# A change to a kernel

A Trainium2 kernel in Tile. Each change is traced through the code before it is run; then its result is given, and at the end why.

## The inputs

From the reference program:

~~~python
D_MODEL = 1024
BATCH = 1
SEQ = 2048
DEPTH = 1
HEAD_DIM = 64
SB_HEADS = 8
SB_WIDTH = SB_HEADS * HEAD_DIM
DIFF_HEADS = 4
DIFF_QK_WIDTH = DIFF_HEADS * 2 * HEAD_DIM
DIFF_V_DIM = 2 * HEAD_DIM
DIFF_WIDTH = DIFF_HEADS * DIFF_V_DIM
BLOCK_Q = 128
NORM_EPS = 1e-6
SPLIT_SIZES = (SB_WIDTH, SB_WIDTH, SB_WIDTH, SB_WIDTH,
               DIFF_QK_WIDTH, DIFF_QK_WIDTH, DIFF_WIDTH, DIFF_WIDTH,
               D_MODEL, D_MODEL)
IN_COLS = sum(SPLIT_SIZES)
kernel_name = "stickbreak_diffattn_gated_hybrid"
_drawn_inputs = setup_inputs
def setup_inputs(seed: int = 0) -> dict:
    key = jax.random.key(seed)
    ks = jax.random.split(key, 14)
    f32 = jnp.float32
    nrm = lambda k, shape, s: jax.random.normal(k, shape, f32) * s
    return {
        "x": nrm(ks[0], (BATCH, SEQ, D_MODEL), 1.0),
        "pre_norm_g": 1.0 + nrm(ks[1], (DEPTH, D_MODEL), 0.02),
        "w_in": nrm(ks[2], (DEPTH, D_MODEL, IN_COLS), D_MODEL ** -0.5),
        "b_gate": nrm(ks[3], (DEPTH, 2 * D_MODEL), 0.02),
        "lambda_q1": nrm(ks[4], (DEPTH, HEAD_DIM), 0.1),
        "lambda_k1": nrm(ks[5], (DEPTH, HEAD_DIM), 0.1),
        "lambda_q2": nrm(ks[6], (DEPTH, HEAD_DIM), 0.1),
        "lambda_k2": nrm(ks[7], (DEPTH, HEAD_DIM), 0.1),
        "subln_g": 1.0 + nrm(ks[8], (DEPTH, DIFF_V_DIM), 0.02),
        "w_o_sb": nrm(ks[9], (DEPTH, SB_WIDTH, D_MODEL), SB_WIDTH ** -0.5),
        "w_o_diff": nrm(ks[10], (DEPTH, DIFF_WIDTH, D_MODEL), DIFF_WIDTH ** -0.5),
        "w_out": nrm(ks[11], (DEPTH, D_MODEL, D_MODEL), D_MODEL ** -0.5),
        "post_norm_g": 1.0 + nrm(ks[12], (DEPTH, D_MODEL), 0.02),
    }
def setup_inputs(seed=0):
    import zlib
    import numpy as np
    out = dict(_drawn_inputs(seed))
    spreads = {}
    factors = {'b_gate': 8.0,
     'lambda_k1': 3.14,
     'lambda_q2': 3.304,
     'subln_g': 4.951,
     'post_norm_g': 4.086}
    for name, (base, spread) in spreads.items():
        noise = np.random.default_rng([zlib.crc32(name.encode()), seed]).standard_normal(out[name].shape)
        drawn = base * np.exp(spread * noise) if base else spread * noise
        out[name] = __import__('jax').numpy.asarray(drawn.astype(out[name].dtype))
    for name, factor in factors.items():
        out[name] = (out[name] * factor).astype(out[name].dtype)
    return out
~~~

## The kernel

This version passes the check below.

~~~python
from contextlib import ExitStack
import concourse.bass as bass
import concourse.tile as tile
from concourse import mybir
from concourse.masks import make_identity
from concourse._compat import with_exitstack
F32 = mybir.dt.float32
F32R = mybir.dt.float32r
BF16 = mybir.dt.bfloat16
I32 = mybir.dt.int32
AF = mybir.ActivationFunctionType
ALU = mybir.AluOpType
AX = mybir.AxisListType
PSUM = bass.MemoryType.PSUM
DRAM = bass.MemoryType.DRAM
P = 128
S = 2048
DM = 1024
NC = DM // P
HALF = 1024
CH = 512
CQ = 256
NPAIR = 4
NDIFF = 4
EPS = 1e-6
LATER = 50
LATER_AV = 200
LEAD = 1
SIDES = ((2, 2, 2, 2, 2, 2, 2, 6), (2, 2, 2, 2, 2, 2, 2, 6))
SCALE = 0.125
LAMBDA_INIT = 0.2
SLOPES = [2.0 ** (-8.0 * (h + 1) / NDIFF) for h in range(NDIFF)]
BIG = 1e30
OFF = dict(sb_q=0, sb_k=512, sb_v=1024, sb_z=1536, df_q=2048, df_k=2560, df_v=3072, df_z=3584, g=4096)
def key_chunks(L):
    out, c = [], 0
    while L - c > 0:
        rest = L - c
        w = min(CH, rest)
        if CH < rest < CH + 256:
            w = rest - 256
        out.append((c, w))
        c += w
    return out
@with_exitstack
def hybrid_layer(ctx: ExitStack, tc: tile.TileContext, x, pre_g, w_in, b_gate, lq1, lk1, lq2, lk2, subln_g, w_o_sb, w_o_df, w_out, post_g, out):
    nc = tc.nc
    x2, out2, w2 = x[0], out[0], w_in[0]
    const = ctx.enter_context(tc.tile_pool(name="const", bufs=1))
    dram = ctx.enter_context(tc.tile_pool(name="dram", bufs=1, space=DRAM))
    hpool = ctx.enter_context(tc.tile_pool(name="hpool", bufs=2))
    small = ctx.enter_context(tc.tile_pool(name="small", bufs=4))
    psS = ctx.enter_context(tc.tile_pool(name="psS", bufs=3, space=PSUM))
    psT = ctx.enter_context(tc.tile_pool(name="psT", bufs=2, space=PSUM))
    psO = ctx.enter_context(tc.tile_pool(name="psO", bufs=1, space=PSUM))
    psP = ctx.enter_context(tc.tile_pool(name="psP", bufs=2, space=PSUM))
    ident = const.tile([P, P], F32, name="ident")
    make_identity(nc, ident)
    identb = const.tile([P, P], BF16, name="identb")
    nc.vector.tensor_copy(identb, ident)
    maskb = const.tile([P, P], BF16, name="maskb")
    nc.gpsimd.memset(maskb, 0.0)
    nc.gpsimd.affine_select(maskb, maskb, pattern=[[-1, P]], compare_op=ALU.is_gt, fill=-BIG, base=0, channel_multiplier=1)
    tc.cur_priority += 1000
    gpre = const.tile([P, NC], F32, name="gpre")
    bg = const.tile([P, 16], F32, name="bg")
    sg08 = const.tile([P, 1], F32, name="sg08")
    with nc.allow_non_contiguous_dma(reason="small vectors"):
        with tc.high_priority():
            nc.sync.dma_start(gpre, pre_g[0].rearrange("(c p) -> p c", p=P))
        nc.sync.dma_start(bg, b_gate[0].rearrange("(c p) -> p c", p=P))
        nc.sync.dma_start(sg08, subln_g[0].rearrange("(p o) -> p o", o=1))
    nc.vector.tensor_scalar_mul(sg08, sg08, 1.0 - LAMBDA_INIT)
    lv = const.tile([P, 4, 64], F32, name="lv")
    for i, a in enumerate((lq1, lk1, lq2, lk2)):
        nc.sync.dma_start(lv[:, i, :], a.to_broadcast((P, 64)))
    ls = const.tile([P, 8], F32, name="ls")
    lscr = const.tile([P, 64], F32, name="lscr")
    for i in range(2):
        nc.vector.tensor_tensor_reduce(lscr, lv[:, 2 * i, :], lv[:, 2 * i + 1, :], scale=1.0, scalar=0.0, op0=ALU.mult, op1=ALU.add, accum_out=ls[:, i:i + 1])
    nc.scalar.activation(ls[:, 2:4], ls[:, 0:2], AF.Sigmoid)
    nc.scalar.activation(ls[:, 4:6], ls[:, 0:2], AF.Sigmoid, scale=-1.0)
    nc.vector.reciprocal(ls[:, 4:6], ls[:, 4:6])
    nc.vector.tensor_mul(ls[:, 2:4], ls[:, 2:4], ls[:, 4:6])
    neglam = const.tile([P, 1], F32, name="neglam")
    nc.vector.tensor_sub(neglam, ls[:, 3:4], ls[:, 2:3])
    nc.vector.tensor_scalar_add(neglam, neglam, -LAMBDA_INIT)
    tc.cur_priority -= 1000
    k_dram = [dram.tile([P, HALF], F32R, name=f"k_dram{i}") for i in range(16)]
    v_dram = [dram.tile([P, 8, P], F32R, name=f"v_dram{i}") for i in range(8)]
    vd_dram = [dram.tile([P, 8, 2 * P], F32R, name=f"vd_dram{i}") for i in range(NDIFF)]
    zb_dram = [dram.tile([P, S], F32, name=f"zb_dram{i}") for i in range(NPAIR)]
    z_dram = [dram.tile([P, S], F32, name=f"z_dram{i}") for i in range(NDIFF)]
    g_dram = [dram.tile([P, S], F32, name=f"g_dram{i}") for i in range(16)]
    uh_dram = [dram.tile([P, S], F32R, name=f"uh_dram{i}") for i in range(8)]
    ul_dram = [dram.tile([P, S], F32R, name=f"ul_dram{i}") for i in range(8)]
    vcarry = const.tile([P, NPAIR], F32, name="vcarry")
    nc.vector.memset(vcarry, 0.0)
    def rsqrt(v, n, name):
        y = small.tile([P, 8], I32, name=f"{name}_y", tag="rs_y")[:, :n]
        t = small.tile([P, 8], F32, name=f"{name}_t", tag="rs_t")[:, :n]
        nc.vector.tensor_scalar(y, v.bitcast(I32), 1, None, ALU.logical_shift_right)
        nc.vector.tensor_scalar(y, y, -1.0, 1597463007.0, ALU.mult, ALU.add)
        yf = y.bitcast(F32)
        for _ in range(4):
            nc.vector.tensor_mul(t, yf, yf)
            nc.vector.scalar_tensor_tensor(t, t, -0.5, v, ALU.mult, ALU.mult)
            nc.vector.scalar_tensor_tensor(yf, t, 1.5, yf, ALU.add, ALU.mult)
        return yf
    class lane:
        def __init__(self, off):
            self.off = off
        def __enter__(self):
            tc.cur_priority = tc.cur_priority + self.off
        def __exit__(self, *e):
            tc.cur_priority = tc.cur_priority - self.off
    def copy(dst, src):
        nc.sync.dma_start(dst.bitcast(F32), src.bitcast(F32))
    def split_w(src, hi, lo, name):
        raw = wpool.tile(list(hi.shape), F32, name=name, tag="raw")
        nc.sync.dma_start(raw, src)
        nc.gpsimd.tensor_scalar(hi, raw, 1.0, 0.0, ALU.mult, ALU.add)
        nc.vector.tensor_sub(lo, raw, hi.bitcast(F32))
    def load_w(col, name):
        hi = wpool.tile([P, 8, P], F32R, name=f"{name}_hi", tag="w_hi")
        lo = wpool.tile([P, 8, P], F32R, name=f"{name}_lo", tag="w_lo")
        src = w2[:, col:col + P].rearrange("(c p) n -> p c n", p=P)
        for k in range(2):
            cs = slice(4 * k, 4 * k + 4)
            split_w(src[:, cs, :], hi[:, cs, :], lo[:, cs, :], f"{name}_raw{k}")
        return hi, lo
    def mm3(ps, w, r, cs):
        n, last = 0, 3 * len(cs) - 1
        for c in cs:
            for a, b in ((w[0], r[0]), (w[0], r[1]), (w[1], r[0])):
                nc.tensor.matmul(ps, a[:, c, :], b[:, c, :], start=n == 0, stop=n == last)
                n += 1
    BUFS = {"K": 3, "V": 3, "Q": 8, "row": 4, "Th": 2, "Tl": 2, "vt": 1, "dv": 1, "zs": 3, "u": 2, "o": 1}
    apool = None
    def T(shape, dt, name, tag):
        return apool.tile(shape, dt, name=name, tag=tag, bufs=BUFS[tag])
    hT = {}
    def build_h(hf, gl):
        t0 = hf * HALF + gl * CH
        ss = small.tile([P, 8], F32, name=f"xss_{hf}_{gl}", tag="xss")
        xs = []
        sqs = [T([P, CH], F32, f"xsq_{hf}_{gl}_{m}", ("vt", "dv")[m]) for m in range(2)]
        for r2 in range(2):
            xt = T([P, 2, DM], F32, f"x_{hf}_{gl}_{r2}", "K" if gl and r2 else "V")
            for k in range(2):
                r = 2 * r2 + k
                nc.sync.dma_start(xt[:, k, :], x2[t0 + r * P:t0 + (r + 1) * P, :])
                for m in range(2):
                    nc.scalar.activation(sqs[m], xt[:, k, m * CH:(m + 1) * CH], AF.Square, accum_out=ss[:, 4 * m + r:4 * m + r + 1])
                xs.append(xt[:, k, :])
        v = small.tile([P, 4], F32, name=f"xv_{hf}_{gl}", tag="xv")
        nc.vector.tensor_add(v, ss[:, 0:4], ss[:, 4:8])
        nc.vector.tensor_scalar(v, v, 1.0 / DM, EPS, ALU.mult, ALU.add)
        rstd = rsqrt(v, 4, f"xr_{hf}_{gl}")
        for r in range(4):
            nc.vector.tensor_scalar_mul(xs[r], xs[r], rstd[:, r:r + 1])
        hh = hpool.tile([P, NC, CH], F32R, name=f"hh_{hf}_{gl}", tag="hh")
        hl = hpool.tile([P, NC, CH], F32R, name=f"hl_{hf}_{gl}", tag="hl")
        for c in range(NC):
            pool, tag = ((psP, "pj"), (psS, "S"))[c % 2]
            ps = pool.tile([P, CH], F32, name=f"hps_{hf}_{gl}_{c}", tag=tag)
            with lane(LATER):
                for r in range(4):
                    nc.tensor.transpose(ps[:, r * P:(r + 1) * P], xs[r][:, c * P:(c + 1) * P], ident)
            nc.scalar.activation(hh[:, c, :], ps, AF.Copy, scale=gpre[:, c:c + 1])
            nc.vector.scalar_tensor_tensor(hl[:, c, :], ps, gpre[:, c:c + 1], hh[:, c, :].bitcast(F32), ALU.mult, ALU.subtract)
        hT[hf, gl] = (hh, hl)
    def proj_ps(w, hf, gl, name):
        ps = psP.tile([P, CH], F32, name=name, tag="pj")
        with lane(LATER):
            mm3(ps, w, hT[hf, gl], range(NC))
        return ps
    def proj_k(st, col, hf, idx, name):
        w = load_w(col, f"{name}_w")
        ka = T([P, S], F32R, f"{name}_a", "K")
        kb = T([P, S], F32R, f"{name}_b", "K")
        st["K"] = ka, kb
        if hf:
            copy(ka[:, :HALF], k_dram[idx])
            copy(kb[:, :HALF], k_dram[idx + 1])
        for gl in range(2):
            ps = proj_ps(w, hf, gl, f"{name}_ps{gl}")
            cs = slice(hf * HALF + gl * CH, hf * HALF + (gl + 1) * CH)
            nc.scalar.activation(ka[0:64, cs], ps[0:64], AF.Copy)
            nc.vector.tensor_sub(ka[64:128, cs], ps[0:64], ka[0:64, cs].bitcast(F32))
            nc.scalar.activation(kb[64:128, cs], ps[64:128], AF.Copy)
            nc.vector.tensor_sub(kb[0:64, cs], ps[64:128], kb[64:128, cs].bitcast(F32))
            yield
        if not hf:
            copy(k_dram[idx], ka[:, :HALF])
            copy(k_dram[idx + 1], kb[:, :HALF])
    def proj_q(st, col, hf, scale, name):
        w = load_w(col, f"{name}_w")
        q = st["Q"] = [[None, None], [None, None]]
        for gl in range(2):
            ps = proj_ps(w, hf, gl, f"{name}_ps{gl}")
            q1s = [T([P, CH], F32R, f"{name}_1_{gl}_{hd}", "Q") for hd in range(2)]
            q2 = T([P, CH], F32R, f"{name}_2_{gl}", "Q")
            for hd in range(2):
                own, other = (slice(0, 64), slice(64, 128)) if hd == 0 else (slice(64, 128), slice(0, 64))
                q1 = q1s[hd]
                nc.scalar.activation(q1[own], ps[own], AF.Copy, scale=scale)
                if scale == 1.0:
                    nc.vector.tensor_sub(q2[own], ps[own], q1[own].bitcast(F32))
                else:
                    nc.vector.scalar_tensor_tensor(q2[own], ps[own], scale, q1[own].bitcast(F32), ALU.mult, ALU.subtract)
                copy(q1[other], q1[own])
                q[hd][gl] = (q1, q2[own])
            yield
    def proj_z(hf, gl, w, name):
        ps = proj_ps(w, hf, gl, name)
        sg = T([P, CH], F32, f"{name}_sg", "dv")
        nc.scalar.activation(sg, ps, AF.Sigmoid)
        zs = T([P, CH], F32, f"{name}_zs", "zs")
        nc.vector.tensor_mul(zs, ps, sg)
        return zs
    def side(hf):
        def z(d):
            w = load_w(OFF["df_z"] + d * P, f"zd{hf}{d}_w")
            for gl in range(2):
                t0 = hf * HALF + gl * CH
                zs = proj_z(hf, gl, w, f"zd{hf}{d}{gl}")
                nc.sync.dma_start(z_dram[d][:, t0:t0 + CH], zs)
                yield
        def g(k):
            w = load_w(OFF["g"] + k * P, f"g{hf}{k}_w")
            for gl in range(2):
                t0 = hf * HALF + gl * CH
                ps = proj_ps(w, hf, gl, f"g{hf}{k}{gl}")
                zs = T([P, CH], F32, f"g{hf}{k}{gl}_s", "zs")
                nc.scalar.activation(zs, ps, AF.Identity, bias=bg[:, k:k + 1])
                nc.sync.dma_start(g_dram[k][:, t0:t0 + CH], zs)
                yield
        return [z(d) for d in range(NDIFF)] + [g(k) for k in range(16)]
    def sb_project(p, hf):
        n = f"s{hf}{p}"
        st = {}
        def v():
            w = load_w(OFF["sb_v"] + p * P, f"{n}v_w")
            V = st["V"] = [T([P, 16, P], F32R, f"{n}v_{hd}", "V") for hd in range(2)]
            if hf:
                for hd in range(2):
                    copy(V[hd][:, 0:8, :], v_dram[2 * p + hd])
            for gl in range(2):
                ps = proj_ps(w, hf, gl, f"{n}v_ps{gl}")
                vt = T([P, CH], F32, f"{n}vt{gl}", "vt")
                nc.scalar.activation(vt, ps, AF.Copy)
                dv = T([P, CH], F32, f"{n}dv{gl}", "dv")
                nc.vector.tensor_sub(dv[:, 0:1], vcarry[:, p:p + 1], vt[:, 0:1])
                nc.vector.tensor_sub(dv[:, 1:], vt[:, 0:CH - 1], vt[:, 1:])
                nc.vector.tensor_copy(vcarry[:, p:p + 1], vt[:, CH - 1:])
                pt = psP.tile([P, 4, P], F32, name=f"{n}vps{gl}", tag="pj")
                with lane(LATER):
                    for b in range(4):
                        nc.tensor.transpose(pt[:, b, :], dv[:, b * P:(b + 1) * P], ident)
                b0 = hf * 8 + gl * 4
                for hd in range(2):
                    hi, lo = (slice(0, 64), slice(64, 128)) if hd == 0 else (slice(64, 128), slice(0, 64))
                    src = pt[:, :, hd * 64:(hd + 1) * 64]
                    nc.scalar.activation(V[hd][:, b0:b0 + 4, hi], src, AF.Copy)
                    nc.vector.tensor_sub(V[hd][:, b0:b0 + 4, lo], src, V[hd][:, b0:b0 + 4, hi].bitcast(F32))
                yield
            if not hf:
                for hd in range(2):
                    copy(v_dram[2 * p + hd], V[hd][:, 0:8, :])
        def z():
            w = load_w(OFF["sb_z"] + p * P, f"{n}z_w")
            for gl in range(2):
                t0 = hf * HALF + gl * CH
                zs = proj_z(hf, gl, w, f"{n}z{gl}")
                nc.sync.dma_start(zb_dram[p][:, t0:t0 + CH], zs)
                yield
        return [proj_q(st, OFF["sb_q"] + p * P, hf, 1.0, f"{n}q"), proj_k(st, OFF["sb_k"] + p * P, hf, 2 * p, f"{n}k"), v(), z()], st
    def store_u(u, idx, t0, name):
        uh = T([P, CH], F32R, f"{name}_uh", "Th")
        ul = T([P, CH], F32R, f"{name}_ul", "Tl")
        nc.scalar.activation(uh, u, AF.Copy)
        nc.vector.tensor_sub(ul, u, uh.bitcast(F32))
        copy(uh_dram[idx][:, t0:t0 + CH], uh)
        copy(ul_dram[idx][:, t0:t0 + CH], ul)
    def load_z(z, t0, name):
        zt = T([P, CH], F32, name, "zs")
        nc.sync.dma_start(zt, z[:, t0:t0 + CH])
        return zt
    def qk(ps, K, q, qs, c0, ww, hd, last=True):
        own = slice(64 * hd, 64 * hd + 64)
        nc.tensor.matmul(ps[:, :ww], q[0][:, qs], K[:, c0:c0 + ww], start=True, stop=False)
        nc.tensor.matmul(ps[:, :ww], q[1][:, qs], K[own, c0:c0 + ww], start=False, stop=last)
    def sb_group(p, hf, hd, gl, K, V, q, u):
        n = f"a{hf}{p}{hd}{gl}"
        G = 2 * hf + gl
        O = psO.tile([P, CH], F32, name=f"{n}_O", tag="O")
        prev = None
        for kc in range(G, -1, -1):
            R = T([P, 4, CH], F32, f"{n}_R{kc}", "row")
            for r in range(4):
                w = P * (r + 1) if kc == G else CH
                ww = max(w, 256)
                qs = slice(r * P, (r + 1) * P)
                ps = psS.tile([P, CH], F32, name=f"{n}_S{kc}{r}", tag="S")
                qk(ps, K, q, qs, kc * CH, ww, hd, kc != G)
                if kc == G:
                    nc.tensor.matmul(ps[:, qs], identb, maskb, start=False, stop=True)
                if r % 2 == 0:
                    bg_ = T([P, 4, CH], F32, f"{n}_b{kc}{r}", "row")
                b, g = bg_[:, 2 * (r % 2), :w], bg_[:, 2 * (r % 2) + 1, :w]
                nc.scalar.activation(b, ps[:, :w], AF.Sigmoid, scale=SCALE)
                nc.scalar.activation(g, ps[:, :w], AF.Sigmoid, scale=-SCALE)
                init = 0.0 if kc == G else prev[:, r, 0:1]
                nc.vector.tensor_tensor_scan(R[:, r, :w][:, ::-1], g[:, ::-1], b[:, ::-1], init, ALU.mult, ALU.subtract)
            prev = R
            for j in range(4):
                r0 = j if kc == G else 0
                pt = psT.tile([P, CH], F32, name=f"{n}_T{kc}{j}", tag="T")
                for r in range(r0, 4):
                    nc.tensor.transpose(pt[:, r * P:(r + 1) * P], R[:, r, j * P:(j + 1) * P], ident)
                hi = T([P, CH], F32R, f"{n}_h{kc}{j}", "Th")
                lo = T([P, CH], F32R, f"{n}_l{kc}{j}", "Tl")
                c0, m0 = r0 * P, min(r0 * P, 256)
                if m0 < c0:
                    nc.gpsimd.memset(hi[:, m0:c0].bitcast(F32), 0.0)
                    nc.gpsimd.memset(lo[:, m0:c0].bitcast(F32), 0.0)
                nc.scalar.activation(hi[:, c0:], pt[:, c0:], AF.Copy)
                nc.vector.tensor_sub(lo[:, c0:], pt[:, c0:], hi[:, c0:].bitcast(F32))
                lhs = V[:, kc * 4 + j, :]
                with lane(LATER_AV):
                    nc.tensor.matmul(O[:, m0:], lhs, hi[:, m0:], start=kc == G and j == 0, stop=False)
                    nc.tensor.matmul(O[:, m0:], lhs, lo[:, m0:], start=False, stop=kc == 0 and j == 3)
            yield 0.7 if kc == G else 1
        own, other = (slice(0, 64), slice(64, 128)) if hd == 0 else (slice(64, 128), slice(0, 64))
        nc.scalar.activation(u[own], O[other], AF.Copy)
        nc.vector.tensor_add(u[own], O[own], u[own])
    def sb_attend(p, hf, st):
        us = [T([P, CH], F32, f"u{hf}{p}{gl}", "u") for gl in range(2)]
        for hd in range(2):
            for gl in range(2):
                yield from sb_group(p, hf, hd, gl, st["K"][hd], st["V"][hd], st["Q"][hd][gl], us[gl])
        for gl in range(2):
            t0 = hf * HALF + gl * CH
            zt = load_z(zb_dram[p], t0, f"uz{hf}{p}{gl}")
            nc.vector.tensor_mul(us[gl], us[gl], zt)
            store_u(us[gl], p, t0, f"us{hf}{p}{gl}")
    def df_project(d, hf):
        n = f"d{hf}{d}"
        st = {}
        def v():
            w = load_w(OFF["df_v"] + d * P, f"{n}v_w")
            V = st["V"] = [None, None]
            if hf:
                V[0] = T([P, 8, 2 * P], F32R, f"{n}V0", "V")
                copy(V[0], vd_dram[d])
            V[hf] = T([P, 8, 2 * P], F32R, f"{n}V1", "V")
            for gl in range(2):
                ps = proj_ps(w, hf, gl, f"{n}v_ps{gl}")
                vt = T([P, CH], F32, f"{n}vt{gl}", "vt")
                nc.scalar.activation(vt, ps, AF.Copy)
                pt = psP.tile([P, 4, P], F32, name=f"{n}vps{gl}", tag="pj")
                with lane(LATER):
                    for b in range(4):
                        nc.tensor.transpose(pt[:, b, :], vt[:, b * P:(b + 1) * P], ident)
                bs = slice(gl * 4, gl * 4 + 4)
                nc.scalar.activation(V[hf][:, bs, 0:P], pt, AF.Copy)
                nc.vector.tensor_sub(V[hf][:, bs, P:2 * P], pt, V[hf][:, bs, 0:P].bitcast(F32))
                yield
            if not hf:
                copy(vd_dram[d], V[0])
        return [proj_q(st, OFF["df_q"] + d * P, hf, SCALE, f"{n}q"), proj_k(st, OFF["df_k"] + d * P, hf, 8 + 2 * d, f"{n}k"), v()], st
    def df_block(d, hf, ii, st, bm, o, ss, l1):
        n = f"f{hf}{d}"
        K, V, Q = st["K"], st["V"], st["Q"]
        i = 8 * hf + ii
        L = P * (i + 1)
        gl, qs = ii // 4, slice((ii % 4) * P, (ii % 4 + 1) * P)
        base = S - P - P * i
        rows = []
        l2 = small.tile([P, 1], F32, name=f"{n}_l2_{ii}", tag="dl2")
        for m in range(2):
            row = T([P, S], F32, f"{n}_row{m}_{ii}", "row")
            mx = small.tile([P, 8], F32, name=f"{n}_mx{m}_{ii}", tag="mx")
            ck = key_chunks(L)
            for ci, (c0, w) in enumerate(ck):
                ps = psS.tile([P, CH], F32, name=f"{n}_S{ii}{m}{ci}", tag="S")
                qk(ps, K[m], Q[m][gl], qs, c0, max(w, 256), m)
                nc.vector.tensor_tensor_reduce(row[:, c0:c0 + w], ps[:, :w], bm[:, base + c0:base + c0 + w], scale=1.0, scalar=-3e38, op0=ALU.add, op1=ALU.max, accum_out=mx[:, ci:ci + 1])
            nc.vector.tensor_reduce(mx[:, 7:8], mx[:, :len(ck)], axis=AX.X, op=ALU.max, negate=True)
            nc.scalar.activation(row[:, :L], row[:, :L], AF.Exp, bias=mx[:, 7:8], accum_out=l1[:, ii:ii + 1] if m == 0 else l2)
            rows.append(row)
        nc.vector.reciprocal(l2, l2)
        nc.vector.scalar_tensor_tensor(l2, l1[:, ii:ii + 1], l2, neglam, ALU.mult, ALU.mult)
        nc.vector.scalar_tensor_tensor(rows[0][:, :L], rows[1][:, :L], l2, rows[0][:, :L], ALU.mult, ALU.add)
        O = psO.tile([P, CH], F32, name=f"{n}_O{ii}", tag="O")
        for j0 in range(0, i + 1, 4):
            nb = min(4, i + 1 - j0)
            pt = psT.tile([P, CH], F32, name=f"{n}_T{ii}{j0}", tag="T")
            for b in range(nb):
                nc.tensor.transpose(pt[:, b * P:(b + 1) * P], rows[0][:, (j0 + b) * P:(j0 + b + 1) * P], ident)
            hi = T([P, CH], F32R, f"{n}_h{ii}{j0}", "Th")
            lo = T([P, CH], F32R, f"{n}_l{ii}{j0}", "Tl")
            nc.scalar.activation(hi[:, :nb * P], pt[:, :nb * P], AF.Copy)
            nc.vector.tensor_sub(lo[:, :nb * P], pt[:, :nb * P], hi[:, :nb * P].bitcast(F32))
            for b in range(nb):
                j = j0 + b
                rhs = V[j // 8][:, j % 8, :]
                nc.tensor.matmul(O[:, :2 * P], hi[:, b * P:(b + 1) * P], rhs, start=j == 0, stop=False)
                nc.tensor.matmul(O[:, :2 * P], lo[:, b * P:(b + 1) * P], rhs, start=False, stop=j == i)
        oo = o[:, ii % 4, :]
        nc.scalar.activation(oo, O[:, P:2 * P], AF.Copy)
        nc.vector.tensor_add(oo, O[:, 0:P], oo)
        sq = T([P, P], F32, f"{n}_sq{ii}", "vt")
        nc.vector.tensor_tensor_reduce(sq, oo, oo, scale=1.0, scalar=0.0, op0=ALU.mult, op1=ALU.add, accum_out=ss[:, ii:ii + 1])
    def df_attend(d, hf, st):
        n = f"f{hf}{d}"
        bm = T([P, S], F32, f"{n}_bm", "row")
        bi = bm.bitcast(I32)
        nc.gpsimd.iota(bi, pattern=[[1, S]], base=P - S, channel_multiplier=-1)
        nc.gpsimd.tensor_scalar(bm, bi, SLOPES[d], 0.0, ALU.mult, ALU.add)
        nc.gpsimd.affine_select(bm, bm, pattern=[[-1, S]], compare_op=ALU.is_ge, fill=-BIG, base=S - P, channel_multiplier=1)
        ss = small.tile([P, 8], F32, name=f"{n}_ss", tag="dss")
        l1 = small.tile([P, 8], F32, name=f"{n}_l1", tag="dl1")
        for gl in range(2):
            o = T([P, 4, P], F32, f"{n}_o{gl}", "o")
            for ii in range(4 * gl, 4 * gl + 4):
                df_block(d, hf, ii, st, bm, o, ss, l1)
                yield 8 * hf + ii + 1
            t0 = hf * HALF + gl * CH
            g4 = slice(4 * gl, 4 * gl + 4)
            v = small.tile([P, 4], F32, name=f"{n}_v{gl}", tag="dv_")
            nc.vector.tensor_mul(v, l1[:, g4], l1[:, g4])
            nc.vector.tensor_scalar_mul(v, v, EPS)
            nc.vector.scalar_tensor_tensor(v, ss[:, g4], 1.0 / P, v, ALU.mult, ALU.add)
            rstd = rsqrt(v, 4, f"{n}_r{gl}")
            pt = psT.tile([P, CH], F32, name=f"{n}_UT{gl}", tag="T")
            for b in range(4):
                nc.vector.tensor_scalar_mul(o[:, b, :], o[:, b, :], rstd[:, b:b + 1])
                nc.tensor.transpose(pt[:, b * P:(b + 1) * P], o[:, b, :], ident)
            u = T([P, CH], F32, f"{n}_u{gl}", "u")
            zt = load_z(z_dram[d], t0, f"{n}_z{gl}")
            nc.vector.scalar_tensor_tensor(u, pt, sg08, zt, ALU.mult, ALU.mult)
            store_u(u, 4 + d, t0, f"{n}us{gl}")
    def load_wo():
        tiles = []
        for m in range(2):
            lo = hpool.tile([P, NC, CH], F32R, name=f"wol{m}", tag="hl")
            hi = hpool.tile([P, NC, CH], F32R, name=f"woh{m}", tag="hh")
            cs = slice(m * CH, (m + 1) * CH)
            for c in range(NC):
                src = (w_o_sb, w_o_df)[c // 4][0][(c % 4) * P:(c % 4 + 1) * P, cs]
                split_w(src, hi[:, c, :], lo[:, c, :], f"wo_raw{m}{c}")
            tiles.append((hi, lo))
        return tiles
    def load_wout():
        out_ = []
        for m in range(2):
            parts = [[], []]
            for k in range(2):
                tag = (("K", "V"), ("row", "row"))[m][k]
                lo = T([P, 4, CH], F32R, f"wtl{m}{k}", tag)
                hi = T([P, 4, CH], F32R, f"wth{m}{k}", tag)
                for c in range(4):
                    r = (4 * k + c) * P
                    split_w(w_out[0][r:r + P, m * CH:(m + 1) * CH], hi[:, c, :], lo[:, c, :], f"wt_raw{m}{k}{c}")
                parts[0].append(hi)
                parts[1].append(lo)
            out_.append(parts)
        return out_
    def load_u(q):
        t0 = q * CQ
        uh = T([P, NC, CQ], F32R, f"uh{q}", "K")
        ul = T([P, NC, CQ], F32R, f"ul{q}", "V")
        for e in range(8):
            copy(uh[:, e, :], uh_dram[e][:, t0:t0 + CQ])
            copy(ul[:, e, :], ul_dram[e][:, t0:t0 + CQ])
        return uh, ul
    def merge(q, wo):
        U = load_u(q)
        t0 = q * CQ
        if q % 2:
            mh, ml = ([T([P, 2, CQ], F32R, f"m{q}{part}{k}", "Q") for k in range(4)] for part in range(2))
        else:
            mh, ml = ([wpool.tile([P, 4, CQ], F32R, name=f"m{q}{part}{k}", tag=("w_hi", "w_lo")[part]) for k in range(2)] for part in range(2))
        mh, ml = ([t[:, c, :] for t in ts_ for c in range(t.shape[1])] for ts_ in (mh, ml))
        for db in range(8):
            n = f"y{q}{db}"
            w = [t[:, :, (db % 4) * P:(db % 4 + 1) * P] for t in wo[db // 4]]
            ps = psP.tile([P, 2, CQ], F32, name=n, tag="pj")
            gt = T([P, 2, CQ], F32, f"{n}g", "zs")
            for br in range(2):
                nc.sync.dma_start(gt[:, br, :], g_dram[8 * br + db][:, t0:t0 + CQ])
                with lane(LATER):
                    mm3(ps[:, br, :], w, U, range(4 * br, 4 * br + 4))
            nc.scalar.activation(gt, gt, AF.Sigmoid)
            nc.vector.tensor_mul(gt, ps, gt)
            nc.gpsimd.tensor_add(gt[:, 0, :], gt[:, 0, :], gt[:, 1, :])
            nc.scalar.activation(mh[db], gt[:, 0, :], AF.Copy)
            nc.vector.tensor_sub(ml[db], gt[:, 0, :], mh[db].bitcast(F32))
        return mh, ml
    def finish(q, M, wt, pgb):
        t0 = q * CQ
        for tb in range(CQ // P):
            rs = slice(t0 + tb * P, t0 + (tb + 1) * P)
            ss = small.tile([P, 2], F32, name=f"oss{q}{tb}", tag="oss")
            xrs, ors = [], []
            for m in range(2):
                cs = slice(m * CH, (m + 1) * CH)
                xr = T([P, CH], F32, f"xr{q}{tb}{m}", "Th")
                nc.sync.dma_start(xr, x2[rs, cs])
                ps = psS.tile([P, CH], F32, name=f"o{q}{tb}{m}", tag="S")
                i = 0
                for c in range(NC):
                    for a, b in ((0, 0), (0, 1), (1, 0)):
                        nc.tensor.matmul(ps, M[a][c][:, tb * P:(tb + 1) * P], wt[m][b][c // 4][:, c % 4, :], start=i == 0, stop=i == 3 * NC - 1)
                        i += 1
                sq = T([P, CH], F32, f"osq{q}{tb}{m}", "vt")
                orow = T([P, CH], F32, f"or{q}{tb}{m}", "Tl")
                nc.scalar.activation(sq, ps, AF.Square, accum_out=ss[:, m:m + 1])
                nc.scalar.activation(orow, ps, AF.Copy)
                xrs.append(xr)
                ors.append(orow)
            v = small.tile([P, 1], F32, name=f"ov{q}{tb}", tag="ov")
            nc.vector.tensor_add(v, ss[:, 0:1], ss[:, 1:2])
            nc.vector.tensor_scalar(v, v, 1.0 / DM, EPS, ALU.mult, ALU.add)
            rstd = rsqrt(v, 1, f"orr{q}{tb}")
            for m in range(2):
                nc.vector.scalar_tensor_tensor(ors[m], ors[m], rstd, pgb[m], ALU.mult, ALU.mult)
                nc.gpsimd.tensor_add(xrs[m], xrs[m], ors[m])
                nc.sync.dma_start(out2[rs, m * CH:(m + 1) * CH], xrs[m])
    with tc.tile_pool(name="wpool", bufs=2, reuse_waits="tile") as wpool, tc.tile_pool(name="att", bufs=1, reuse_waits="tile") as apool:
        build_h(0, 0)
        build_h(0, 1)
        heads = [(hf, sb, i) for hf in range(2) for sb in (1, 0) for i in range(4)]
        project = lambda hf, sb, i: (sb_project if sb else df_project)(i, hf)
        def run(steps):
            for f in steps:
                for _ in f:
                    pass
        steps, st = project(*heads[0])
        run(steps)
        sides = side(0)
        for k, (hf, sb, i) in enumerate(heads):
            nxt = heads[k + 1] if k + 1 < len(heads) else None
            turn = nxt and nxt[0] != hf
            fill = [sides.pop(0) for _ in range(SIDES[hf][k % 8])]
            after, st2 = [], None
            if nxt and not turn:
                steps, st2 = project(*nxt)
                fill += steps if sb else steps[:1]
                after = [] if sb else steps[1:]
            total = 8 * hf + 4.8 if sb else sum(range(8 * hf + 1, 8 * hf + 9))
            n_fill, done, at = 2 * len(fill), 0, 0.0
            def stream():
                for f in fill:
                    yield from f
            fs = stream()
            for w in (sb_attend if sb else df_attend)(i, hf, st):
                at += w
                while done < n_fill and done < LEAD + n_fill * at / total:
                    done += 1
                    next(fs, None)
            for _ in fs:
                pass
            run(after)
            if turn:
                assert not sides
                for gl in range(2):
                    build_h(1, gl)
                steps, st2 = project(*nxt)
                run(steps)
                sides = side(1)
            st = st2
        assert not sides
        wo = load_wo()
        M = merge(0, wo)
        wt = load_wout()
        pgb = [T([P, CH], F32, f"pgb{m}", "u") for m in range(2)]
        for m in range(2):
            nc.sync.dma_start(pgb[m], post_g[:, m * CH:(m + 1) * CH].to_broadcast((P, CH)))
        for q in range(S // CQ):
            M2 = merge(q + 1, wo) if q + 1 < S // CQ else None
            finish(q, M, wt, pgb)
            M = M2
_INS = ["x", "pre_norm_g", "w_in", "b_gate", "lambda_q1", "lambda_k1", "lambda_q2", "lambda_k2", "subln_g", "w_o_sb", "w_o_diff", "w_out", "post_norm_g"]
_OUTS = [((1, 2048, 1024), "float32")]
def kernel(**inputs):
    import numpy as _np
    import concourse.bacc as _bacc
    import concourse.tile as _tile
    from concourse import mybir as _mybir
    from concourse.bass_utils import run_bass_kernel_spmd as _run
    nc = _bacc.Bacc("TRN2", target_bir_lowering=False, num_devices=1)
    arrays, args = {}, []
    for name in _INS:
        a = _np.ascontiguousarray(inputs[name])
        arrays[f"in_{name}_dram"] = a
        args.append(nc.dram_tensor(f"in_{name}_dram", a.shape, _mybir.dt.from_np(a.dtype), kind="ExternalInput").ap())
    for i, (shape, dtype) in enumerate(_OUTS):
        dt = _mybir.dt.from_np(_np.dtype(dtype))
        args.append(nc.dram_tensor(f"out_{i}_dram", shape, dt, kind="ExternalOutput").ap())
    with _tile.TileContext(nc) as tc:
        hybrid_layer(tc, *args)
    r = _run(nc, [arrays], core_ids=[0])
    got = tuple(r.results[0][f"out_{i}_dram"] for i in range(len(_OUTS)))
    return got[0]
~~~

## The check

Each version is built for the chip and then run in the instruction-level simulator with its race detector on. The run must end, and the outputs must be finite and agree with the reference within bounds. A version can fail by a data race, a semaphore race, a deadlock, NaN or inf, wrong values, a read of memory that it has not written, or a refusal by the build. The simulator fills memory that was never written with NaN and refuses most reads of bytes that still belong to an earlier tile. Tile gives a tile its slot at its first write; tiles of one tag take their slots in the order in which the code first writes them, while other ready work may be reordered; a deadlock over slots is found when the kernel is built. The race detector takes semaphore waits and drains, with what follows from them, as order. Queue order serves between TensorE's matmuls and transposes, except in the row-tile case below; on another engine it does not order a compute instruction's write after an earlier compute instruction's read, whatever the distance. It also counts as data races, when nothing orders them, two engines on one PSUM bank and 32-partition quadrant, reads included; two matmuls from different row tiles of one tiling mode into one bank and quadrant; and two Pool instructions in which different Q7 cores both read or both write the same 16 partitions, the cores being counted from each operand's start partition. A wait on an engine's compute instruction covers its earlier compute instructions. Most reads of SBUF or PSUM bytes last written under another tensor's name are refused, padding included.

## Change 1, to the kernel above

~~~diff
--- before.py
+++ after.py
@@ -140,13 +140,13 @@
     def T(shape, dt, name, tag):
         return apool.tile(shape, dt, name=name, tag=tag, bufs=BUFS[tag])
     hT = {}
-    def build_h(hf, gl):
+    def load_x(hf, gl, tags):
         t0 = hf * HALF + gl * CH
         ss = small.tile([P, 8], F32, name=f"xss_{hf}_{gl}", tag="xss")
         xs = []
         sqs = [T([P, CH], F32, f"xsq_{hf}_{gl}_{m}", ("vt", "dv")[m]) for m in range(2)]
         for r2 in range(2):
-            xt = T([P, 2, DM], F32, f"x_{hf}_{gl}_{r2}", "K" if gl and r2 else "V")
+            xt = T([P, 2, DM], F32, f"x_{hf}_{gl}_{r2}", tags[r2])
             for k in range(2):
                 r = 2 * r2 + k
                 nc.sync.dma_start(xt[:, k, :], x2[t0 + r * P:t0 + (r + 1) * P, :])
@@ -159,6 +159,8 @@
         rstd = rsqrt(v, 4, f"xr_{hf}_{gl}")
         for r in range(4):
             nc.vector.tensor_scalar_mul(xs[r], xs[r], rstd[:, r:r + 1])
+        return xs
+    def build_h(hf, gl, xs):
         hh = hpool.tile([P, NC, CH], F32R, name=f"hh_{hf}_{gl}", tag="hh")
         hl = hpool.tile([P, NC, CH], F32R, name=f"hl_{hf}_{gl}", tag="hl")
         for c in range(NC):
@@ -530,16 +532,23 @@
                 nc.gpsimd.tensor_add(xrs[m], xrs[m], ors[m])
                 nc.sync.dma_start(out2[rs, m * CH:(m + 1) * CH], xrs[m])
     with tc.tile_pool(name="wpool", bufs=2, reuse_waits="tile") as wpool, tc.tile_pool(name="att", bufs=1, reuse_waits="tile") as apool:
-        build_h(0, 0)
-        build_h(0, 1)
+        for gl in range(2):
+            build_h(0, gl, load_x(0, gl, ("V", "KV"[gl])))
         heads = [(hf, sb, i) for hf in range(2) for sb in (1, 0) for i in range(4)]
         project = lambda hf, sb, i: (sb_project if sb else df_project)(i, hf)
         def run(steps):
             for f in steps:
                 for _ in f:
                     pass
+        def by_chunk(a, b):
+            for _ in range(2):
+                for f in (a, b):
+                    next(f)
+                    yield
+            for f in (a, b):
+                next(f, None)
         steps, st = project(*heads[0])
-        run(steps)
+        run([by_chunk(*steps[:2]), *steps[2:]])
         sides = side(0)
         for k, (hf, sb, i) in enumerate(heads):
             nxt = heads[k + 1] if k + 1 < len(heads) else None
@@ -552,6 +561,9 @@
                 after = [] if sb else steps[1:]
             total = 8 * hf + 4.8 if sb else sum(range(8 * hf + 1, 8 * hf + 9))
             n_fill, done, at = 2 * len(fill), 0, 0.0
+            if turn:
+                fill[-2:] = [by_chunk(*fill[-2:])]
+                xs = [load_x(1, 0, "VV"), load_x(1, 1, "KV")]
             def stream():
                 for f in fill:
                     yield from f
@@ -567,9 +579,9 @@
             if turn:
                 assert not sides
                 for gl in range(2):
-                    build_h(1, gl)
+                    build_h(1, gl, xs[gl])
                 steps, st2 = project(*nxt)
-                run(steps)
+                run([by_chunk(*steps[:2]), *steps[2:]])
                 sides = side(1)
             st = st2
         assert not sides
~~~

### Trace

1. The diff, hunk by hunk.
 - `build_h` is split. `load_x(hf, gl, tags)` keeps the DMA of x, the Squares (tags `vt`, `dv`), `rsqrt` (tags `rs_y`, `rs_t`) and the scaling, with x-tile tags taken from `tags[r2]`.
 - `return xs` ends it. The new `build_h(hf, gl, xs)` keeps the `hh`/`hl` tiles and the transposes through `pj` and `S`.
 - The start passes ("V","V") and then ("V","V") or ("V","K") per gl. `by_chunk` interleaves two generators, and the first head's q and k projections go through it.
 - At the turn the last two fills are chunked, and both `load_x(1, ...)` calls run before the attention, with tags "VV" and "KV".
 - After the attention, `build_h(1, gl, xs[gl])` uses those tiles, and the next head's q and k are chunked.

2. First half. Is the tag choice the old one? gl=0 gives `("V", "KV"[0])`, so V, V. gl=1 gives `("V", "K")`. The old expression `"K" if gl and r2 else "V"` yields the same four tags. V holds three x tiles and K one. `build_h(0, 0, ...)` follows its own `load_x`, so the order is unchanged.

3. `by_chunk(a, b)` on proj_q and proj_k: a1, b1, a2, b2, then `next(f, None)` on each. `next(a)` loads q's weights and writes chunk 0; `next(b)` loads k's.
 - `w_hi` and `w_lo` have 2 slots each, and exactly two pairs are live. v's weights wait for q's last matmul, which has no dependence on v.
 - `raw` tiles are released by each split.
 - Q takes 3 tiles per chunk, 6 of 8.
 - proj_k's tail, `copy(k_dram[idx], ka[:, :HALF])`, is reached by the final `next(f, None)`. No write is dropped.

4. `by_chunk` on `fill[-2:]` at the turn. `turn` is true at k=7 (hf 0, differential head 3), where `fill` is six side generators, since 14 of the 20 were popped before. No projection steps are added. The last two are g(14) and g(15), and chunking yields four times, as two generators of two did. `n_fill` is 12 and was taken before the merge, so the count agrees. Both weight pairs fit the two slots.

5. The moved loads at k=7. What holds tag V, with `"V": 3`? Head 3's `V[hf] = T([P, 8, 2 * P], ...)` is one tile, since hf=0 skips V[0]'s reload. It is read by every block through `rhs = V[j // 8][:, j % 8, :]`, so it lives until the end of this attention.
 - x_1_0_0 takes the second slot and x_1_0_1 the third.
 - x_1_1_0 takes K: ka and kb of this head hold two of three, so the third is available once head 2 is finished.
 - x_1_1_1 asks for a fourth V slot.

6. Who can release a V slot for x_1_1_1? Either the head's V tile, after all eight `df_block` calls, or an x_1_0 tile. The latter's last readers are the transposes in `build_h(1, 0, ...)`, written after the attention. Delay alone is harmless if the attention can run without anything from `load_x(1, 1)`, since ready work may be reordered past the waiting DMA. So the question is which tags the two share.

7. Shared tag `vt`, with `"vt": 1`. In `load_x(1, 1)`, `sqs[0]` is a `vt` tile written by four Squares, two of which read x_1_1_1. It cannot be released before x_1_1_1 is loaded. `df_block` writes `sq = T([P, P], F32, f"{n}_sq{ii}", "vt")`, which is later in code order. Tiles of one tag are first written in code order, so sq of ii=0 cannot be written until xsq_1_1_0 has come and gone.

8. Does that stop the whole attention, or only the statistics? `tensor_tensor_reduce(sq, oo, oo, ..., accum_out=ss[:, ii:ii + 1])` fills ss for ii=0. After ii=3 the code computes `v` from `ss[:, g4]`, then `rsqrt`, then scales and transposes o.
 - `"o": 1`, so the o tile of gl=1 waits for that.
 - Block 4 can fill psO's only O tile, but its `nc.scalar.activation(oo, O[:, P:2 * P], AF.Copy)` writes o of gl=1, which has no slot.
 - Block 5's O therefore never gets its bank, and blocks 5 to 7 never read V. The head's V tile stays held.

9. A second closure on the small pool: `rsqrt` in `load_x(1, 1)` first writes `rs_y` and `rs_t`. It needs v from all four ss columns, hence x_1_1_1. The attention's `rsqrt(v, 4, f"{n}_r{gl}")` uses the same tags later in order, so it too waits. Four buffers do not help, because the order of first writes binds.

10. Can the other route open, with `build_h(1, 0)` running early to release an x_1_0 tile? The side projections need pj, weights and `zs`. The two `zt` loads can pin at most two of three `zs` slots, so hh_0_0 may well be released.
 - But `build_h` puts odd c in `(psS, "S")`, and its S tiles come after every S tile of the attention in code order.
 - The attention's S tiles of late blocks are read into `row` tiles. `row` has 4 slots: bm takes one, and each block takes two.
 - Block 5 stalls at O, so its `rows` cannot be fully consumed: `Th` and `Tl` have two slots each, and its hi and lo are held by matmuls into O. With L = 768, block 5 needs two transpose groups, and later rows run out of slots. Block 7 needs two more row tiles, which do not arrive.
 - So the S tile of c=1 never gets its turn. Chunk c=1 of every x_1_0 row stays unread, and neither tile is released.

11. The cycle: x_1_1_1 waits for a V slot; the V slot waits for the attention's end or `build_h(1, 0)`; both wait for o of gl=1; that waits for sq and rsqrt; and these wait for xsq_1_1 and the rs tiles of `load_x(1, 1)`, which need x_1_1_1. Before the diff, `build_h(1, gl)` came after the attention, when head 3's V tile was free, so three V requests met three slots.

12. Remaining places: operands, engines and shapes are those already in use. Values and accumulation groups are unchanged. `xs` is set only when `turn`, and is used only there.

13. Weighing: the start and the chunked projections close. With head 3's V tile, the early loads ask for four V slots out of three, and the blocked load holds `vt` and the rsqrt order that the attention needs. No schedule consistent with first-write order escapes, and the cycle is over slots, so it should show at build time before any value is computed. Forecast: deadlock.

Verdict before the run: it deadlocks (chance of passing: 4 in 100).

### Result

The version deadlocked.

~~~text
DeadlockException: Deadlock detected!
Tile s10k_a_7931 (needed by I-7933, InstDMACopy from kernel.py::118) is waiting for a slot of tag 'K' of pool 'att' (bufs=3); all of that tag's slots are held by d03k_a_6655, d03k_b_6656, x_1_1_0_6840.
Tile x_1_1_1_6847 (needed by I-6848, InstDMACopy from kernel.py::152) is waiting for a slot of tag 'V' of pool 'att' (bufs=3); all of that tag's slots are held by d03V1_6727, x_1_0_0_6800, x_1_0_1_6807.
Tile f03_sq0_6917 (needed by I-6918, InstCustomDveAnt from kernel.py::417) is waiting for a slot of tag 'vt' of pool 'att' (bufs=1); all of that tag's slots are held by xsq_1_1_0_6838.
Tile f03_row1_6_7472 (needed by I-7477, InstCustomDveAnt from kernel.py::391) is waiting for a slot of tag 'row' of pool 'att' (bufs=4); all of that tag's slots are held by f03_bm_6877, f03_row0_4_7247, f03_row0_5_7333, f03_row0_6_7460.
Tile f03_S701_7634 (needed by I-7635, InstMatmult from kernel.py::294) is waiting for a slot of tag 'S' of pool 'psS' (bufs=3); all of that tag's slots are held by f03_S610_7474, f03_S611_7478, f03_S700_7630.
Tile s10z_w_raw0_8123 (needed by I-8124, InstDMACopy from kernel.py::121) is waiting for a slot of tag 'raw' of pool 'wpool' (bufs=2); all of that tag's slots are held by s10v_w_raw0_8029, s10v_w_raw1_8033.
Tile s10v_w_hi_8027 (needed by I-8031, InstTensorScalarPtr from kernel.py::122) is waiting for a slot of tag 'w_hi' of pool 'wpool' (bufs=2); all of that tag's slots are held by s10k_w_hi_7921, s10q_w_hi_7877.
If the tiles on a line above must be live at the same time, raise bufs= for their tag or give some of them another tag.
  line 615, in kernel: with _tile.TileContext(nc) as tc:
~~~

## Trying a fix

Steps 5 and 11 found it: the 'V' line shows x_1_1_1_6847 waiting on d03V1_6727, x_1_0_0_6800 and x_1_0_1_6807, while the 'vt' line shows f03_sq0_6917 behind xsq_1_1_0_6838. Only `load_x(1, 1, "KV")` exceeds the three V slots, so it must follow head 3's attention.

~~~diff
--- before.py
+++ after.py
@@ -564,5 +564,5 @@
             if turn:
                 fill[-2:] = [by_chunk(*fill[-2:])]
-                xs = [load_x(1, 0, "VV"), load_x(1, 1, "KV")]
+                xs = [load_x(1, 0, "VV")]
             def stream():
                 for f in fill:
@@ -579,4 +579,5 @@
             if turn:
                 assert not sides
+                xs.append(load_x(1, 1, "KV"))
                 for gl in range(2):
                     build_h(1, gl, xs[gl])
~~~

Before the attention V now holds head 3's V and two x tiles: three of three. The early `vt`, `dv` and `rs` tiles depend only on loads that wait at most for head 2, so the attention can finish and free the slot for x_1_1_1. No space is added. The remaining risk is a fault hidden in `by_chunk`, but two weight pairs fit two slots and six Q tiles fit eight, so a pass is likely. Chance of passing: 91 in 100.

The patched version passed the check.

The run confirms the slot cure: the patched version builds and agrees with the reference; it was not run on a chip. It takes back the hoist of `load_x(1, 1, "KV")` above head 3's attention; `load_x(1, 0, "VV")` and `by_chunk` stay. "it must follow" is too strong for the whole call: its K tile had a slot, and only its second x tile exceeded V. No run tested the two hunks apart.

## Why change 1 failed

The deciding rule is the stated one on slots: tiles of one tag are first written in code order, and a tile needs a free slot at its first write. Before the change, `build_h(1, gl)` loaded x after head 3's attention, so its V, `vt`, `rs_y` and `rs_t` tiles came after the attention's own and could not hold it back.

On a chip. The build stops while the instructions are being ordered, so no program exists and nothing reaches a chip.

The trace in hindsight. The forecast was right, with the right root. Steps 5 to 7 decided it.

Step 2 is false in saying that gl=0 gives V, V and gl=1 gives V, K: `"KV"[0]` is K and `"KV"[1]` is V, so gl=0 gives V, K and gl=1 gives V, V. The old expression put K at gl=1, so the tags are not the old ones tile by tile, and step 1's list of the start tags is wrong in the same way. The count of three x tiles in V and one in K holds, and the patched version keeps this line.

Step 8 is false in "Block 4 can fill psO's only O tile": its transposes into tag `T` come after the blocked `{n}_UT{gl}` tile, and `f03_row0_4` is still held. Step 10 repeats it with "Block 5 stalls at O" and "its hi and lo are held by matmuls into O"; block 5 likewise waits behind that `T` tile. Step 11's "both wait for o of gl=1" should name that tile too. Step 9's "all four ss columns" is wrong in the number: `v` adds `ss[:, 0:4]` and `ss[:, 4:8]`, which are eight columns.

The failing result settles that rows run out, already at `f03_row1_6`, and that later `S` tiles get no turn.

To carry over. When a load is hoisted above a phase, count the slots of every tag its whole helper writes against the tiles live through that phase. Scratch tags that the phase writes too, such as `vt` and `rs_y`, also put the phase's tiles of those tags behind the hoisted load's in first-write order.
